# A change to a kernel

A Trainium2 kernel in Tile. Each change is traced through the code before it is run; then its result is given, and at the end why.

## The inputs

From the reference program:

~~~python
D_MODEL = 1024
BATCH = 1
SEQ = 1024
DEPTH = 1
D_MIX = D_MODEL
SB_HEAD_DIM = 64
SB_WIDTH = D_MIX // 2
SB_HEADS = SB_WIDTH // SB_HEAD_DIM
GDN_HEAD_DIM = 128
GDN_WIDTH = D_MIX - SB_WIDTH
GDN_HEADS = GDN_WIDTH // GDN_HEAD_DIM
CONV_WIDTH = 4
CHUNK = 64
BLOCK_Q = 128
EPS = 1e-6
IN_SPLITS = (SB_WIDTH, SB_WIDTH, SB_WIDTH, SB_WIDTH,
             GDN_WIDTH, GDN_WIDTH, GDN_WIDTH, GDN_WIDTH,
             GDN_HEADS, GDN_HEADS)
D_IN = sum(IN_SPLITS)
kernel_name = "hybrid_stickbreak_gated_deltanet_block"
_drawn_inputs = setup_inputs
def setup_inputs(seed: int = 0) -> dict:
    key = jax.random.key(seed)
    ks = jax.random.split(key, 10)
    f32 = jnp.float32
    x = jax.random.normal(ks[0], (BATCH, SEQ, D_MODEL), f32)
    norm1_w = 1.0 + 0.02 * jax.random.normal(ks[1], (DEPTH, D_MODEL), f32)
    w_in = jax.random.normal(ks[2], (DEPTH, D_MODEL, D_IN), f32) * D_MODEL ** -0.5
    sb_norm_w = 1.0 + 0.02 * jax.random.normal(ks[3], (DEPTH, SB_HEAD_DIM), f32)
    gdn_conv_w = jax.random.normal(ks[4], (DEPTH, CONV_WIDTH, 3 * GDN_WIDTH), f32) * CONV_WIDTH ** -0.5
    gdn_A_log = jnp.log(jax.random.uniform(ks[5], (DEPTH, GDN_HEADS), f32, 1.0, 16.0))
    dt = jnp.exp(jax.random.uniform(ks[6], (DEPTH, GDN_HEADS), f32, float(np.log(1e-3)), float(np.log(1e-1))))
    gdn_dt_bias = dt + jnp.log(-jnp.expm1(-dt))
    gdn_norm_w = 1.0 + 0.02 * jax.random.normal(ks[7], (DEPTH, GDN_HEAD_DIM), f32)
    w_out = jax.random.normal(ks[8], (DEPTH, D_MIX, D_MODEL), f32) * D_MIX ** -0.5
    final_norm_w = 1.0 + 0.02 * jax.random.normal(ks[9], (D_MODEL,), f32)
    return {"x": x, "norm1_w": norm1_w, "w_in": w_in, "sb_norm_w": sb_norm_w,
            "gdn_conv_w": gdn_conv_w, "gdn_A_log": gdn_A_log, "gdn_dt_bias": gdn_dt_bias,
            "gdn_norm_w": gdn_norm_w, "w_out": w_out, "final_norm_w": final_norm_w}
def setup_inputs(seed=0):
    import zlib
    import numpy as np
    out = dict(_drawn_inputs(seed))
    spreads = {}
    factors = {'norm1_w': 3.154, 'sb_norm_w': 6.45, 'gdn_norm_w': 7.69, 'final_norm_w': 2.846}
    for name, (base, spread) in spreads.items():
        noise = np.random.default_rng([zlib.crc32(name.encode()), seed]).standard_normal(out[name].shape)
        drawn = base * np.exp(spread * noise) if base else spread * noise
        out[name] = __import__('jax').numpy.asarray(drawn.astype(out[name].dtype))
    for name, factor in factors.items():
        out[name] = (out[name] * factor).astype(out[name].dtype)
    return out
~~~

## The kernel

This version passes the check below. Parts that the changes do not touch are left out, as marked.

~~~python
import heapq
from contextlib import ExitStack
import numpy as np
import concourse.bass as bass
import concourse.tile as tile
from concourse import mybir
from concourse.masks import make_identity
F32 = mybir.dt.float32
F32R = mybir.dt.float32r
I32 = mybir.dt.int32
AF = mybir.ActivationFunctionType
ALU = mybir.AluOpType
AX = mybir.AxisListType
P = 128
T = 1024
D = 1024
NB = T // P
NK = D // P
SBH = 8
SBD = 64
GH = 4
EPS = 1e-6
ORDER = "v0 G0 v1 G1 z0 k0 G2 k1 G3 k2 z1 k3 z2 z3 z4 z5 z6 z7".split()
WINDOWS = 3
OUT_WEIGHTS, DELTA, WEIGHTS, BANK, WINDOW, OUTPUT, RESULT, DECAYS = -1, 0, 2, 5, 10, 12, 20, 25
SAME = 130
HOPS = {"A": 145, "G": 75, "P": 197, "V": 130, "S": 900}
TO_PE = 70
PORT = 60
def _rsqrt(V, pool, y, a, n, tag):
    u = pool.tile([P, n], F32, tag=tag, name=tag) if pool else tag
    V.tensor_scalar(y.bitcast(I32), a.bitcast(I32), -0.5, float(0x5F3759DF), ALU.mult, ALU.add)
    for _ in range(3):
        V.scalar_tensor_tensor(u, y, -0.5, y, ALU.mult, ALU.mult)
        V.tensor_tensor(u, u, a, ALU.mult)
        r = V.scalar_tensor_tensor(y, u, 1.5, y, ALU.add, ALU.mult)
    return r
def _rsqrt1(V, y, a, h, u):
    V.tensor_scalar(y.bitcast(I32), a.bitcast(I32), -0.5, float(0x5F3759DF), ALU.mult, ALU.add)
    V.tensor_scalar(h, a, -0.5, None, ALU.mult)
    for _ in range(3):
        V.scalar_tensor_tensor(u, y, h, y, ALU.mult, ALU.mult)
        V.scalar_tensor_tensor(y, u, 1.5, y, ALU.add, ALU.mult)
# ... lines 44 to 55 left out
        self.reads, self.ops, self.before, self.prev = [], [], before, None
# ... lines 57 to 76 left out
        self.ck, self.pool, self.space, self.before = ck, pool, space, list(before)
        self.slots, self.all, self.last = {}, [], {}
    def tile(self, shape, dtype, name, tag=None, bufs=1):
        if tag is None:
            t = self.pool.tile(shape, dtype, name=name)
        else:
            t = self.pool.tile(shape, dtype, tag=tag, bufs=bufs, name=name)
        key = tag or name
        slots = self.slots.setdefault(key, [])
        before = list(self.before)
        if len(slots) == bufs:
            old = next((r for r in slots if r.idle(self.ck.now)), slots[0])
            slots.remove(old)
            before += old.ops
        r = Region(shape, self.space, before)
        r.prev = self.last.get(key)
        self.last[key] = r
        slots.append(r)
        self.all.append(r)
        self.ck.regions[t.tensor.name] = r
        return t
    def room(self, tag, bufs):
        slots = self.slots.get(tag, ())
# ... lines 100 to 102 left out
class Model:
# ... lines 104 to 111 left out
        self.held = {"V": 0.0, "G": 0.0}
        for e, real in engines.items():
            setattr(self, e, Recorder(self, e, real))
    def at(self, t, f, *args):
# ... lines 116 to 203 left out
    def start(self, eng):
# ... lines 205 to 216 left out
        if op.port:
            wait = max(0.0, self.held["G" if eng == "V" else "V"] - self.now)
# ... lines 219 to 229 left out
    def pull(self):
        if self.pe and not self.pe_busy and not self.pe[0].waits:
# ... lines 232 to 234 left out
            at = max(self.now, op.ready, self.pe_began + 0.834 * op.columns)
# ... lines 236 to 267 left out
    if eng == "V" and name in ("tensor_scalar", "tensor_copy") and outs[0].space != bass.MemoryType.PSUM and outs[0].shape[-1] % 2 == 0:
# ... lines 269 to 298 left out
            return 147 + (1.76 if args[0].tensor.name.startswith("sg") else 2.105) * n
# ... lines 300 to 305 left out
class Stream:
    def __init__(self, gen, prio, other):
        self.gen, self.prio, self.other = gen, prio, other
        self.waits, self.gate = [], None
    def ready(self, ck):
        if self.gate and not self.gate():
            return False
        return all(o.end is not None and o.end + HOPS[o.eng] + TO_PE <= ck.now for o in self.waits)
# ... lines 314 to 340 left out
def block(tc, xT_d, x_d, n1_d, wE_d, wQ_d, wC_d, conv_d, alog_d, dtb_d, mixw_d, wo_d, fnw_d, out_d):
    nc = tc.nc
    ck = Model({"V": nc.vector, "A": nc.scalar, "G": nc.gpsimd, "P": nc.tensor, "S": nc.sync})
    V, A, G, TE, S = ck.V, ck.A, ck.G, ck.P, ck.S
    with ExitStack() as top:
# ... lines 346 to 350 left out
        cst = open_pool("cst")
        dr = open_pool("dr", bass.MemoryType.DRAM)
# ... lines 353 to 356 left out
        pc = lambda: pst("pc", 1)
        pz = lambda: pst("pz", 4)
# ... lines 359 to 365 stand in the diff
        dtb = cst.tile([P, GH], F32, name="dtb")
        rstd = cst.tile([P, NB], F32, name="rstd")
        rs8 = cst.tile([P, NB], F32, name="rs8")
        ns8 = cst.tile([P, NB], F32, name="ns8")
        rbc = cst.tile([P, T], F32, name="rbc")
        make_identity(nc, ident)
        V.memset(step[:, 0:384], 0.0)
        rsg = cst.tile([P, GH, NB], F32, name="rsg")
        gsc = {n: cst.tile([P, GH, NB], F32, name=n) for n in ("beta", "cum", "eg", "neg", "egl", "kd")}
# ... lines 375 to 380 stand in the diff
        dt_s = dr.tile([GH, 2, P, 4, P], F32, name="dt_s")
        xd0 = dr.tile([16, 16], F32, name="xd0")
        xds = [dr.tile([32 * 1024 + 528], F32, name=f"xd{i}") for i in range(2)]
        at_ = open_pool("att", side="right")
        proj_ctx = top.enter_context(ExitStack())
        pr = open_pool("pr", side="right")
        px = open_pool("px", ctx=proj_ctx, side="right")
        xh = px.tile([P, NK, T], F32R, name="xh")
# ... lines 389 to 394 stand in the diff
            def load(self):
                ck.prio, prio = WEIGHTS, ck.prio
                for u in range(2):
                    r = pr.tile([P, 512], F32, tag="wer", bufs=2, name="wer")
                    S.dma_start(r, wE_d[self.e, :, u * 512:u * 512 + 512])
                    self.raw.append(r)
                ck.prio = prio
            def split(self):
                ck.prio, prio = WEIGHTS, ck.prio
                r = self.raw[len(self.hl)]
                h = pr.tile([P, 4, P], F32R, tag="weh", bufs=3, name="weh")
                l = pr.tile([P, 4, P], F32R, tag="wel", bufs=3, name="wel")
                hf = h.rearrange("p k e -> p (k e)")
                A.activation(hf, r, AF.Copy)
                G.tensor_tensor(l.rearrange("p k e -> p (k e)"), r, hf.bitcast(F32), ALU.subtract)
                self.hl.append((h, l))
                ck.prio = prio
        def mm3(out, lh, ll, rh, rl, start, stop):
            TE.matmul(out, lh, rh, start=start, stop=False)
            TE.matmul(out, lh, rl, start=False, stop=False)
            TE.matmul(out, ll, rh, start=False, stop=stop)
        def q_evac(pt, i, half):
            t = s0.tile([P, 2, 512], F32, tag="xr", bufs=8, name="xq")
            hi, lo = t[:, 0, :], t[:, 1, :]
            A.activation(hi.bitcast(F32R), pt, AF.Copy)
# ... lines 420 to 426 stand in the diff
        ga = sm[:, 384:448].rearrange("p (b e) -> p b e", e=8)
        xg, ab, ug, y1, y2, hn = [sm[:, 448 + 32 * i:480 + 32 * i].rearrange("p (h c) -> p h c", h=GH) for i in range(6)]
        gl, ssx, ux, ea = sm[:, 640:672], sm[:, 672:680], sm[:, 680:688], sm[:, 688:692]
        qp = [pp(), pp(), pz(), pc(), pz(), pz(), pz(), po()]
        for _ in range(8):
            TE.matmul(qp[7][:, 0:P], ident, ident, start=True, stop=True)
        for k in range(NK):
            w = s0.tile([P, 512], F32, tag="wcr", bufs=6, name="wq")
            wh = s0.tile([P, 512], F32R, tag="wqh", bufs=2, name="wqh")
            wl = s0.tile([P, 512], F32R, tag="wql", bufs=2, name="wql")
            xr = s0.tile([P, T], F32, tag="xr", bufs=8, name="xr")
            n = 1 if k else 2
            for u in range(n):
                hs, es = slice(u * 512, T // n + u * 512), slice(u * 256, 512 // n + u * 256)
                S.dma_start(xr[:, hs], xT_d[k * P:(k + 1) * P, hs])
                S.dma_start(w[:, es], wQ_d[:, k, es])
                if k == 0 and u == 0:
                    S.dma_start(n1, n1_d)
                A.activation(wh[:, es], w[:, es], AF.Copy)
                V.tensor_tensor(wl[:, es], w[:, es], wh[:, es].bitcast(F32), ALU.subtract)
                A.activation(xh[:, k, hs], xr[:, hs], AF.Copy, scale=n1[:, k:k + 1])
                V.scalar_tensor_tensor(xl[:, k, hs], xr[:, hs], n1[:, k:k + 1], xh[:, k, hs].bitcast(F32), ALU.mult, ALU.subtract)
            for j in (range(8) if k else (0, 2, 4, 6, 1, 3, 5, 7)):
                i, hs = j // 2, slice((j % 2) * 512, (j % 2) * 512 + 512)
                es = slice(i * P, (i + 1) * P)
                mm3(qp[j], wh[:, es], wl[:, es], xh[:, k, hs], xl[:, k, hs], k == 0, k == NK - 1)
        S.dma_start(alog, alog_d.partition_broadcast(P))
# ... lines 454 to 474 left out
        def v_evac(pt, b, col, h0):
            src = pt[:, col:col + 256].rearrange("p (h d) -> p h d", d=SBD)
            v2 = at_.tile([P, 4, 2, SBD], F32R, tag=("al", "ah")[b % 2], bufs=2, name="v2e")
# ... lines 478 to 481 left out
        G.affine_select(triu, ones, pattern=[[1, P]], compare_op=ALU.is_ge, fill=0.0, base=0, channel_multiplier=-1)
# ... lines 483 to 498 left out
        gd = open_pool("gd", ctx=gdn_ctx, before=s0.ops())
        xinv = gd.tile([P, 8, P], F32, name="xinv")
        xs = gd.tile([P, 8, 16], F32, name="xs")
        G.memset(xinv, 0.0)
        flags = {}
        gst = {}
# ... lines 505 to 529 left out
        def decays(me):
# ... lines 531 to 550 left out
            TE.matmul(gp[:, 0:n32], triu, hf, start=True, stop=True)
            TE.matmul(gp[:, n32:2 * n32], ones, hf, start=True, stop=True)
# ... lines 553 to 563 left out
            TE.transpose(ct[0:n32, 0:P], fl(cum), ident)
            TE.transpose(ct[0:n32, P:2 * P], fl(gsc["eg"]), ident)
            cs = at_.tile([P, 2 * P], F32, tag="al", bufs=2, name="cs")
            V.tensor_copy(cs[0:n32], ct[0:n32, 0:2 * P])
            S.dma_start(cum_s.rearrange("a h c j -> (h c) a j"), cs[0:n32].rearrange("p (a j) -> p a j", a=2))
            yield
            me.other = DECAYS
# ... lines 571 to 577 stand in the diff
                    A.activation(dt, dt, AF.Exp)
                    S.dma_start(dt_s[h, g], dt)
                    yield
            A.activation(gsc["beta"], ga[:, :, 0:4].rearrange("p c h -> p h c"), AF.Sigmoid)
            me.other = DELTA + 0.7
            flags["dec"] = True
        def k_evac(i):
            def evac(pt, half):
                hs = slice(half * 512, (half + 1) * 512)
                lo = pr.tile([P, 512], F32R, tag="kt", bufs=2, name="kt")
                kt = lo.bitcast(F32)
                first(V.tensor_tensor, kt, pt, rbc[:, hs], ALU.mult)
                hi = pr.tile([P, 512], F32R, tag="sqh", bufs=1, name="sqh")
                A.activation(hi, kt, AF.Copy)
                G.tensor_tensor(lo, kt, hi.bitcast(F32), ALU.subtract)
# ... lines 593 to 596 left out
        def z_evac(i):
            def evac(pt, half):
                hs = slice(half * 512, (half + 1) * 512)
                zt = pr.tile([P, 512], F32, tag="kt", bufs=2, name="zt")
                first(V.tensor_tensor, zt, pt, rbc[:, hs], ALU.mult)
                zs = pr.tile([P, 512], F32, tag="sqh", bufs=1, name="zs")
                A.activation(zs, zt, AF.Sigmoid)
                r = G.tensor_tensor(zt, zt, zs, ALU.mult)
                if i == NK - 1:
                    gate7.append(zt)
                    return r
# ... lines 608 to 617 stand in the diff
                pre = gd.tile([P, 515], F32, tag="pre", bufs=2, name="pre")
                if half == 0:
                    V.memset(pre[:, 0:3], 0.0)
                else:
                    V.tensor_copy(pre[:, 0:3], last[0][:, 512:515])
                last.append(pre)
                first(V.tensor_tensor, pre[:, 3:515], pt, rbc[:, half * 512:(half + 1) * 512], ALU.mult)
                ac = gd.tile([P, 512], F32, tag="ac", name="ac")
                first(A.activation, pt, pre[:, 0:512], AF.Copy, scale=wv[:, 0:1])
                for i in range(1, 4):
# ... lines 628 to 648 stand in the diff
                for n, (name, ok) in enumerate(todo):
                    if ok():
                        del todo[n]
                        if name[0] == "v":
                            return name, None
                        e = {"k": 0, "z": 16}.get(name[0])
                        e = 4 + 4 * int(name[2]) + int(name[1]) if name[0] == "G" else e + int(name[1])
# ... lines 656 to 659 left out
            def split(nxt, n):
                while nxt and nxt[1] and len(nxt[1].hl) < n:
                    nxt[1].split()
            nxt = take()
            split(nxt, 2)
            while nxt:
                name, cols = nxt
                if name[0] == "v":
                    nxt = take()
                    split(nxt, 2)
                    yield from values(int(name[1]))
                    continue
                fill.prio = 100
                for half in range(2):
                    hs = slice(half * 512, (half + 1) * 512)
                    yield lambda: ps.room("pp", 2)
                    pt = pp()
                    for k in range(NK):
                        n = 8 * half + k
                        if n == 2:
                            nxt = take()
                        if n == 8:
                            split(nxt, 1)
                        if n == 12:
                            split(nxt, 2)
                        h, l = cols.hl[k // 4]
                        mm3(pt, h[:, k % 4, :], l[:, k % 4, :], xh[:, k, hs], xl[:, k, hs], k == 0, k == NK - 1)
                        if k < NK - 1:
                            yield
                    if half == 0:
                        if name[0] == "G":
# ... lines 691 to 698 stand in the diff
                    nxt = take()
                    if nxt is None and todo:
                        yield lambda: any(ok() for _, ok in todo)
                        nxt = take()
                    split(nxt, 2)
            flags["proj"] = True
        def until(name):
            yield lambda: name in flags
            yield flags[name]
        def delta_pre():
            yield lambda: "v0" in flags
            yield from decays(pre)
# ... lines 711 to 725 stand in the diff
        def delta_scan():
            for h in range(GH):
                for g in range(2):
                    u = 2 * h + g
                    yield lambda: f"i{u}" in flags
                    yield from until(f"q{u}")
                    yield from gdn_chain(h, g)
# ... lines 733 to 748 stand in the diff
                    TE.transpose(tp[:, j * P:(j + 1) * P], kq[:, j, which, :], ident)
                for j in range(4):
                    A.activation(nkv[:, j, :], tp[:, j * P:(j + 1) * P], AF.Square, accum_out=ss[:, which, j:j + 1])
                sq = [("A", 250)] * 4
                if which == 0:
# ... lines 754 to 773 stand in the diff
                    c = 2 * i + j
                    TE.matmul(gpt[:, j * 256:(j + 1) * 256], kq[:, c, 0, :], kq[:, c, :, :].rearrange("p a t -> p (a t)"),
                              start=True, stop=True)
                gv = gpt.rearrange("p (j a t) -> p j a t", j=2, a=2)
                V.tensor_tensor(at[:, 2 * i:2 * i + 2, :], gv[:, :, 1, :], dt[:, 2 * i:2 * i + 2, :], ALU.mult)
                for j in range(2):
                    c = 2 * i + j
                    r = V.scalar_tensor_tensor(nm[:, c, :], gpt[:, j * 256:j * 256 + P], mr2b[:, c:c + 1], dt[:, c, :], ALU.mult, ALU.mult)
# ... lines 782 to 802 stand in the diff
            bdf = bd.rearrange("n k i -> n (k i)")
            br = gd.tile([P, 16, 32], F32, tag="br", name="br")
# ... lines 805 to 823 stand in the diff
            S.dma_start(nb.rearrange("p k i -> p (k i)")[:, 0:496], bdf[:, 16:512].unsqueeze(1).to_broadcast([32, 4, 496]))
            xa = gd.tile([P, 4, 32], F32, tag="tm", name="xa")
            S.dma_start(xa.rearrange("p r i -> p (r i)"), rows)
            xb = gd.tile([P, 16, 16], F32, tag="xb", name="xb")
            yield S.dma_start(xb.rearrange("p k i -> p (k i)"), xe.rearrange("(n u) f -> n (u f)", u=2).unsqueeze(1).to_broadcast([32, 4, 256]))
            def times(dst, left, right):
                for v in range(2):
                    t = pz().rearrange("p (r j k) -> p r j k", r=2, j=16)
# ... lines 832 to 842 stand in the diff
            wc = gd.tile([P, 8, 32], F32, tag="wc", name="wc")
            r = V.transpose(wc.rearrange("p c i -> p (c i)"), xc.rearrange("p c i -> p (c i)"))
            wy = gd.tile([P, 8, 64], F32, tag="br", name="wy")
            W = wy[0:64]
            G.memset(W[0:32, :, 32:64], 0.0)
# ... lines 848 to 850 left out
            quads = [slice(32 * q, 32 * q + 32) for q in range(4)]
            y1p = pz()
            yv = y1p[:, 0:256].rearrange("p (c i) -> p c i", c=8)
            for q in range(2):
                o = 64 * q
                for c in range(8):
                    TE.matmul(yv[o + 32:o + 64, c, :], nm(c, slice(o, o + 32), slice(o + 32, o + 64)), wc[o:o + 32, c, :], start=True, stop=True)
            y1 = gd.tile([P, 8, 32], F32, tag="yt", name="y1")
# ... lines 859 to 867 left out
            for q in range(2):
                o = 64 * q
                for c in range(8):
                    TE.matmul(xv[o:o + 32, c, :], y1[o + 32:o + 64, c, :], xc[o + 32:o + 64, c, :], start=True, stop=True)
            for c in range(8):
                TE.matmul(xv[32:64, c, :], xc[32:64, c, :], y1[32:64, c, :], start=True, stop=True)
            r = V.tensor_copy(W[32:64, :, 0:32], xv[32:64])
            for q in range(2):
                o = 64 * q
                V.tensor_copy(X[o:o + 32, :, o + 32:o + 64], xv[o:o + 32])
# ... lines 878 to 880 left out
            for c in range(8):
                TE.matmul(yv2[64:128, c, :], nm(c, slice(0, 64), slice(64, 128)), W[:, c, :], start=True, stop=True)
# ... lines 883 to 885 left out
            for c in range(8):
                TE.matmul(xv2[0:64, c, :], wy[64:128, c, :], X[64:128, c, 64:128], start=True, stop=True)
# ... lines 888 to 898 stand in the diff
                bank = pc()
                ks, tx = [bank[:, n * P:(n + 1) * P] for n in range(2)]
                if c == 0:
                    xc = nkv[:, 0, :]
                else:
                    TE.matmul(ks, kq[:, j, 0, :], s_prev, start=True, stop=True)
                    xc = gd.tile([P, P], F32, tag="xct", bufs=2, name="xct")
                    yield V.scalar_tensor_tensor(xc, ks, gsc["neg"][:, h, c:c + 1], nkv[:, j, :], ALU.mult, ALU.add)
                TE.matmul(tx, X[:, j, :], xc, start=True, stop=True)
                vr = gd.tile([P, P], F32, tag="vr", bufs=2, name="vr")
                r = None
                if c < NB - 1:
                    v2 = gd.tile([P, P], F32, tag="v2", bufs=2, name="v2")
                    r = V.tensor_scalar(v2, tx, r2k[:, j:j + 1], None, ALU.mult)
                t_vr = A.activation(vr, tx, AF.Copy, scale=r2b[:, j:j + 1])
                yield r
                if c < NB - 1:
                    ds = pz()[:, 0:P]
                    TE.matmul(ds, kn[:, j, :], v2, start=True, stop=True)
                    s_new = gd.tile([P, P], F32, tag="state", bufs=3, name="state")
                    if c == 0:
                        t_s = V.tensor_copy(s_new, ds)
                    else:
                        t_s = V.scalar_tensor_tensor(s_new, s_prev, gsc["egl"][:, h, c:c + 1], ds, ALU.mult, ALU.add)
# ... lines 923 to 925 left out
                def out(c=c, j=j, s_in=s_prev, vr=vr):
                    ob = pz()[:, 0:P]
                    if c > 0:
                        TE.matmul(ob, kq[:, j, 1, :], s_in, start=True, stop=False)
                    TE.matmul(ob, at[:, j, :], vr, start=(c == 0), stop=True)
                    oe = gd.tile([P, P], F32, tag="goe", bufs=2, name="goe")
# ... lines 932 to 935 left out
                pend.append(out)
                if c < NB - 1:
# ... lines 938 to 944 stand in the diff
            V.scalar_tensor_tensor(sso, sso, 1.0 / (P * P), t0, ALU.mult, ALU.mult)
            V.tensor_scalar(sso, sso, EPS, None, ALU.add)
            _rsqrt(V, gd, t0, sso, 4, "t0u")
            st["done"] = V.scalar_tensor_tensor(rsg[:, h, 4 * g:4 * g + 4], rq, P ** -0.5, t0, ALU.mult, ALU.mult)
        hd = {}
        ccs = []
        def attention():
            yield lambda: "sp" in flags
            for i in range(2):
                ccs.append(at_.tile([P, T + 1], F32, tag="cc", bufs=2, name="cc"))
                V.memset(ccs[i][:, T:T + 1], 0.0)
            for h in range(SBH):
                yield lambda: f"k{h // 2}" in flags
# ... lines 958 to 964 stand in the diff
                for t, src in ((q2, qk_s[i, :, r, :].rearrange("n d t -> d n t")), (kh, twice(qk_s[4 + i, 0])), (kl, twice(qk_s[4 + i, 1]))):
                    loads.append(S.dma_start(t.bitcast(F32), src.bitcast(F32)))
                S.dma_start(v2.bitcast(F32), v_s[:, :, h].rearrange("b s u d -> s b (u d)").bitcast(F32))
                hd[h] = (q2, kh, kl, v2)
                yield loads
                for w in range(4):
                    tok = f"w{w}"
                    yield lambda: busy[tok] == 0 and len([1 for v in busy if v[0] == "w" and busy[v]]) < WINDOWS
                    busy[tok] = 1
                    yield Stream(window(h, w, tok), 10 + 0.01 * (4 * h + w), WINDOW + 0.01 * (4 * h + w))
                    yield lambda: f"s{h}{w}" in flags
            yield lambda: f"e{SBH - 1}3" in flags
        def window(h, w, tok):
            q2, kh, kl, v2 = hd[h]
            sg2 = at_.tile([P, 2, 256 * (w + 1)], F32, tag=f"sg{w}", name="sg")
            prods = []
            for i in range(2):
                b = 2 * w + i
                end = (b + 1) * P
                sg = sg2[:, i, :]
                cc = ccs[i][:, T - end:T + 1]
                cuts = (0, 384, end) if end == 640 else (*range(0, end, 512), end)
                for s0, s1 in list(zip(cuts, cuts[1:]))[::-1]:
                    n = s1 - s0
                    z = pz()
                    TE.matmul(z[:, 0:n], q2[:, b * P:(b + 1) * P], kh[:, s0:s1], start=True, stop=False)
                    TE.matmul(z[:, 0:n], q2[:, b * P:(b + 1) * P], kl[:, s0:s1], start=False, stop=True)
                    A.activation(sg[:, s0:s1], z[:, 0:n], AF.Sigmoid, scale=rs8[:, b:b + 1])
                    A.activation(z[:, 0:n], z[:, 0:n], AF.Sigmoid, scale=ns8[:, b:b + 1])
                    own = step[:, 512 - n:512][:, ::-1] if s1 == end else step[:, 0:1].to_broadcast([P, n])
                    V.tensor_tensor_scan(cc[:, s0:s1][:, ::-1], z[:, 0:n][:, ::-1], own,
                                         0.0 if s1 == end else cc[:, s1:s1 + 1], ALU.mult, ALU.max)
                    if s0:
                        yield
                prods.append(G.tensor_tensor(sg[:, 0:end], sg[:, 0:end], cc[:, 1:end + 1], ALU.mult))
# ... lines 1000 to 1005 left out
            for j in range(w + 2):
                if j <= w:
# ... lines 1008 to 1011 left out
                    tp = pz()
                    for u, (s, i) in enumerate(blocks):
                        TE.transpose(tp[:, u * P:(u + 1) * P], sg2[:, i, s * P:(s + 1) * P], ident)
                    ah = at_.tile([P, 512], F32R, tag="ah", bufs=2, name="ah")
                    al = at_.tile([P, 512], F32R, tag="al", bufs=2, name="al")
                    A.activation(ah[:, 0:n * P], tp[:, 0:n * P], AF.Copy)
                    r = V.tensor_tensor(al[:, 0:n * P], tp[:, 0:n * P], ah[:, 0:n * P].bitcast(F32), ALU.subtract)
                    if j == w:
                        busy["T"] = 0
                        busy[tok] = 0
                    parts.append((ah, al, r))
                    yield
                if j == 0:
                    continue
                if j == 1:
                    yield lambda: busy["po"] == 0
                    busy["po"] = 1
                    ov = po()
                ah, al, r = parts[j - 1]
                yield r
                for s in (2 * (j - 1), 2 * (j - 1) + 1):
                    i0 = 0 if s <= 2 * w else 1
                    c = slice(256 * (s % 2), 256 * (s % 2) + (1 if i0 else 2) * P)
                    for m, t in enumerate((ah, al)):
                        TE.matmul(ov[:, i0 * P:256], v2[:, s, :], t[:, c], start=(s == 0 and m == 0), stop=(s == 2 * w + 1 and m == 1))
# ... lines 1037 to 1039 left out
            o2 = at_.tile([P, 256], F32, tag="o2", name="o2")
# ... lines 1041 to 1043 left out
            for i in range(2):
                TE.transpose(op[:, i * P:(i + 1) * P], o2[:, i * P:(i + 1) * P], ident)
            oe = at_.tile([P, 2, SBD], F32, tag="oe", bufs=2, name="oe")
            V.tensor_reduce(oe, op[:, 0:256].rearrange("p (i u d) -> p i d u", i=2, u=2), AX.X, ALU.add)
            flags[f"e{h}{w}"] = S.dma_start(o_s[2 * w:2 * w + 2, :, h * SBD:(h + 1) * SBD].rearrange("b t d -> t b d"), oe)
            yield
        wts = {}
# ... lines 1051 to 1057 stand in the diff
        def wo_split(k):
            w, pool = wts[k], pools[k // 4]
            wh, wl = [pool.tile([P, D], F32R, name=f"wo{n}{k}") for n in "hl"]
            A.activation(wh, w, AF.Copy, scale=mixw[:, k:k + 1])
            wts[k] = (wh, wl, V.scalar_tensor_tensor(wl, w, mixw[:, k:k + 1], wh.bitcast(F32), ALU.mult, ALU.subtract))
        def out_weights():
            yield lambda: "g" in flags
            gdn_ctx.close()
            pools[0] = open_pool("f0", before=gd.ops())
            flags["pool0"] = True
            yield lambda: "l0" in flags or f"e{SBH - 1}0" not in flags or "z3" not in flags
            for k in range(4):
                yield wo_raw(k)
                wo_split(k)
            flags["wo"] = True
            yield lambda: f"s{SBH - 1}3" in flags
            for k in (4, 5):
                wo_raw(k)
            yield lambda: "proj" in flags
            proj_ctx.close()
            pools[1] = open_pool("f1", before=px.ops(), side="right")
            for k in (6, 7):
                wo_raw(k)
            fnw = wts["fnw"] = pools[1].tile([P, D], F32, name="fnw")
            S.dma_start(fnw, fnw_d.partition_broadcast(P))
            flags["fnw"] = True
            for k in range(4, NK):
                wo_split(k)
            flags["wo2"] = True
# ... lines 1087 to 1112 left out
        def prepare():
            for b in range(NB):
# ... lines 1115 to 1123 left out
                for g in range(2):
# ... lines 1125 to 1131 left out
                    tp = pz()
# ... lines 1133 to 1148 left out
        def product():
            for b in range(NB):
# ... lines 1151 to 1161 left out
                for g, n, k in steps:
# ... lines 1163 to 1175 left out
                    if k == NK - 1:
                        V.tensor_tensor(y[:, hs], ys[n], xr[:, hs], ALU.add)
                        if last:
                            A.activation(xr[:, hs], y[:, hs], AF.Square, scale=D ** -0.5, accum_out=sy[:, n:n + 1])
                            G.tensor_tensor(y[:, hs], y[:, hs], wts["fnw"][:, hs], ALU.mult)
                            if n == 1:
                                V.scalar_tensor_tensor(sy[:, 0:1], sy[:, 0:1], EPS, sy[:, 1:2], ALU.add, ALU.add)
                    yield
                ry = pools[1].tile([P, 1], F32, tag="ry", bufs=2, name="ry")
                os_ = slice(b * P, (b + 1) * P)
                if last:
                    V.tensor_tensor(sy[:, 0:1], sy[:, 0:1], sy[:, 2:3], ALU.add)
# ... lines 1188 to 1192 left out
                else:
                    A.activation(xr, y, AF.Square, scale=D ** -0.5, accum_out=sy[:, 0:1])
                    V.tensor_scalar(sy[:, 0:1], sy[:, 0:1], EPS, None, ALU.add)
                    _rsqrt1(V, ry, sy[:, 0:1], sy[:, 1:2], sy[:, 2:3])
                    V.scalar_tensor_tensor(y, y, ry[:, 0:1], wts["fnw"], ALU.mult, ALU.mult)
                    S.dma_start(out_d[os_, :], y)
                flags[f"f{b}"] = True
        fill = Stream(projections(), 100, RESULT)
# ... lines 1201 to 1207 stand in the diff
            for a, b in zip(ops, ops[1:]):
                tc.add_manual_dep(b.ins, a.ins.name, order, reason="order")
def kernel(x, norm1_w, w_in, sb_norm_w, gdn_conv_w, gdn_A_log, gdn_dt_bias, gdn_norm_w, w_out, final_norm_w):
    import numpy as np
    import concourse.bacc as bacc
    from concourse.bass_utils import run_bass_kernel_spmd
    arrays = layout(x, norm1_w, w_in, sb_norm_w, gdn_conv_w, gdn_A_log, gdn_dt_bias, gdn_norm_w, w_out, final_norm_w)
    nc = bacc.Bacc("TRN2", target_bir_lowering=False, num_devices=1, dynamic_dma_scratch_size=1024)
    args = [nc.dram_tensor(n, a.shape, mybir.dt.from_np(a.dtype), kind="ExternalInput").ap() for n, a in arrays.items()]
    args.append(nc.dram_tensor("out", (T, D), F32, kind="ExternalOutput").ap())
# ... lines 1218 to 1220 left out
    return r.results[0]["out"].reshape(1, T, D)
def layout(x, norm1_w, w_in, sb_norm_w, gdn_conv_w, gdn_A_log, gdn_dt_bias, gdn_norm_w, w_out, final_norm_w):
# ... lines 1223 to 1225 left out
    w = np.asarray(w_in)[0].reshape(NK, P, -1)
# ... lines 1227 to 1236 left out
~~~

## The check

Each version is built for the chip and then run in the instruction-level simulator with its race detector on. The run must end, and the outputs must be finite and agree with the reference within bounds. A version can fail by a data race, a semaphore race, a deadlock, NaN or inf, wrong values, a read of memory that it has not written, or a refusal by the build. The simulator fills memory that was never written with NaN and refuses most reads of bytes that still belong to an earlier tile. Tile gives a tile its slot at its first write; tiles of one tag take their slots in the order in which the code first writes them, while other ready work may be reordered; a deadlock over slots is found when the kernel is built. The race detector takes semaphore waits and drains, with what follows from them, as order. Queue order serves between TensorE's matmuls and transposes, except in the row-tile case below; on another engine it does not order a compute instruction's write after an earlier compute instruction's read, whatever the distance. It also counts as data races, when nothing orders them, two engines on one PSUM bank and 32-partition quadrant, reads included; two matmuls from different row tiles of one tiling mode into one bank and quadrant; and two Pool instructions in which different Q7 cores both read or both write the same 16 partitions, the cores being counted from each operand's start partition. A wait on an engine's compute instruction covers its earlier compute instructions. Most reads of SBUF or PSUM bytes last written under another tensor's name are refused, padding included.

## Change 1, to the kernel above

~~~diff
--- before.py
+++ after.py
@@ -359,7 +359,6 @@
         po = lambda: pst("po", 1)
         step = cst.tile([P, 512], F32, name="step")
         ident = step[:, 384:512]
-        n1 = cst.tile([P, NK], F32, name="n1")
         conv = cst.tile([P, 12, 4], F32, name="conv")
         mixw = cst.tile([P, NK], F32, name="mixw")
         alog = cst.tile([P, GH], F32, name="alog")
@@ -375,6 +374,7 @@
         qk_s = dr.tile([8, 2, P, T], F32R, name="qk_s")
         v_s = dr.tile([NB, P, SBH, 2, SBD], F32R, name="v_s")
         gate_s = dr.tile([NK, P, T], F32, name="gate_s")
+        g_s = dr.tile([GH, 3, P, T], F32, name="g_s")
         o_s = dr.tile([NB, P, 512], F32, name="o_s")
         og_s = dr.tile([NB, P, GH, P], F32, name="og_s")
         cum_s = dr.tile([2, GH, NB, P], F32, name="cum_s")
@@ -389,6 +389,7 @@
         xl = px.tile([P, NK, T], F32R, name="xl")
         s0_ctx = top.enter_context(ExitStack())
         s0 = open_pool("s0", ctx=s0_ctx)
+        n1 = s0.tile([P, NK], F32, name="n1")
         class Columns:
             def __init__(self, e):
                 self.e, self.raw, self.hl = e, [], []
@@ -420,7 +421,7 @@
             V.tensor_tensor(lo.bitcast(F32R), pt, hi, ALU.subtract)
             S.dma_start(qk_s[i, :, :, half * 512:(half + 1) * 512].rearrange("a p t -> p a t").bitcast(F32), t)
         chl = []
-        for tag, bufs in (("kh", 1), ("kl", 1), ("q2", 1), ("v2a", 2), ("v2a", 2), ("cc", 2), ("cc", 2), ("sg3", 1)):
+        for tag, bufs in (("kh", 1), ("kl", 1), ("q2", 1), ("v2a", 1), ("sg1", 1), ("cc", 2), ("cc", 2), ("sg3", 1)):
             chl.append(at_.tile([P, 2, 520], F32R, tag=tag, bufs=bufs, name="chl"))
         sm = at_.tile([P, 768], F32, tag="sg2", name="sm")
         ones, triu, zero = [sm[:, i * P:(i + 1) * P] for i in range(3)]
@@ -571,7 +572,7 @@
             for h in range(GH):
                 for g in range(2):
                     hc = slice(4 * g, 4 * g + 4)
-                    dt = gd.tile([P, 4, P], F32, tag=("kn", "at", "nkv")[(2 * h + g) % 3], bufs=3, name="dt")
+                    dt = gd.tile([P, 4, P], F32, tag=("kn", "at", "nkv")[(2 * h + g) % 3], bufs=4, name="dt")
                     S.dma_start(dt, cum_s[0, h, hc].partition_broadcast(P))
                     G.tensor_tensor(dt, dt, cum[:, h, hc].unsqueeze(2).to_broadcast([P, 4, P]), ALU.subtract)
                     G.affine_select(dt, dt, pattern=[[0, 4], [1, P]], compare_op=ALU.is_ge, fill=-1e4, base=0, channel_multiplier=-1)
@@ -608,10 +609,6 @@
                 return S.dma_start(gate_s[i, :, hs], zt)
             return evac
         def g_evac(h, kind):
-            if kind == 1:
-                gst[h] = dict(kq=[])
-            if kind == 2:
-                gst[h]["vt"] = gd.tile([P, NB, P], F32, tag="vt", name="vt")
             wv = conv[:, 4 * kind + h, :]
             last = []
             def evac(pt, half):
@@ -628,21 +625,15 @@
                     first(V.scalar_tensor_tensor, ac if i == 3 else pt, pre[:, i:i + 512], wv[:, i:i + 1], pt, ALU.mult, ALU.add)
                 sg = pre[:, 0:512]
                 A.activation(sg, ac, AF.Sigmoid)
-                if kind == 1:
-                    gst[h]["kq"].append(gd.tile([P, 4, 2, P], F32, tag="kq", bufs=5, name="kq"))
-                if kind == 2:
-                    dst = gst[h]["vt"][:, 4 * half:4 * half + 4, :]
-                else:
-                    dst = gst[h]["kq"][half][:, :, 1 - kind, :]
-                return G.tensor_tensor(dst, ac.rearrange("p (c t) -> p c t", c=4),
-                                       sg.rearrange("p (c t) -> p c t", c=4), ALU.mult)
+                G.tensor_tensor(sg, ac, sg, ALU.mult)
+                return S.dma_start(g_s[h, kind, :, half * 512:half * 512 + 512], sg)
             return evac
         def projections():
             todo = []
             for step in ORDER:
                 if step[0] == "G":
                     h = int(step[1])
-                    todo += [(f"G{h}{kind}", (lambda h=h: h < 2 or f"i{2 * h - 4}" in flags)) for kind in (1, 0, 2)]
+                    todo += [(f"G{h}{kind}", lambda: True) for kind in (1, 0, 2)]
                 else:
                     todo.append((step, lambda: True))
             def take():
@@ -691,8 +682,6 @@
                             ev = g_evac(int(name[1]), int(name[2]))
                         else:
                             ev = {"k": k_evac, "z": z_evac}[name[0]](int(name[1]))
-                    if half and name[0] == "G" and name[1] > "1":
-                        yield lambda: f"c{2 * int(name[1]) - 4}" in flags
                     flags[name if half else name + ".0"] = ev(pt, half)
                     yield
                 if nxt is None:
@@ -711,15 +700,32 @@
             for h in range(GH):
                 for g in range(2):
                     u = 2 * h + g
-                    yield from until(f"G{h}2" if g else f"G{h}2.0")
-                    yield lambda: (u < 2 or f"i{u - 2}" in flags) and (u < 3 or f"c{u - 3}" in flags)
-                    if u > 2:
-                        yield flags[f"c{u - 3}"]
+                    yield from until(f"l{u}g")
                     yield from gdn_pre(h, g)
+        def delta_load():
+            yield lambda: "dec" in flags
+            for h in range(GH):
+                for g in range(2):
+                    u = 2 * h + g
+                    gst[h, g] = {}
+                    half = "" if g else ".0"
+                    yield lambda: u < 4 or f"c{u - 4}" in flags
+                    if u > 3:
+                        yield flags[f"c{u - 4}"]
+                    kq = gd.tile([P, 4, 2, P], F32, tag="kq", bufs=4, name="kq")
+                    ts = slice(512 * g, 512 * g + 512)
+                    loads = []
+                    for kind in (1, 0):
+                        yield lambda: f"G{h}{kind}{half}" in flags
+                        loads.append(S.dma_start(kq[:, :, 1 - kind, :], g_s[h, kind, :, ts].rearrange("p (c t) -> p c t", c=4)))
+                    gst[h, g].update(kq=kq)
+                    flags[f"l{u}g"] = loads
+                    yield lambda: f"G{h}2{half}" in flags and (u == 0 or f"q{u - 1}" in flags)
+                    vt = gd.tile([P, 4, P], F32, tag="vt", name="vt")
+                    flags[f"v{u}g"] = S.dma_start(vt.rearrange("p c t -> p (c t)"), g_s[h, 2, :, ts])
+                    gst[h, g].update(vt=vt)
         def delta_solve():
             for h in range(GH):
-                for g in range(2):
-                    yield from until(f"p{2 * h + g}")
                 yield from gdn_inv(h)
                 for g in range(2):
                     flags[f"i{2 * h + g}"] = True
@@ -733,16 +739,16 @@
                     flags[f"c{u}"] = gst[h, g]["done"]
             flags["g"] = True
         def gdn_pre(h, g):
-            st = gst[h, g] = {}
-            kq, vt = gst[h]["kq"][g], gst[h]["vt"]
+            st = gst[h, g]
+            kq = st["kq"]
             cs = slice(4 * g, 4 * g + 4)
-            kn = gd.tile([P, 4, P], F32, tag="kn", bufs=3, name="kn")
+            kn = gd.tile([P, 4, P], F32, tag="kn", bufs=4, name="kn")
             ss = gd.tile([P, 2, 4], F32, tag="ss", name="ss")
             cb = gd.tile([P, 4, P], F32, tag="cb", name="cb")
             S.dma_start(cb, cum_s[1, h, cs].partition_broadcast(P))
-            dt = gd.tile([P, 4, P], F32, tag="dt", bufs=2, name="dt")
+            dt = gd.tile([P, 4, P], F32, tag="dt", bufs=4, name="dt")
             S.dma_start(dt, dt_s[h, g])
-            nkv = gd.tile([P, 4, P], F32, tag="nkv", bufs=3, name="nkv")
+            nkv = gd.tile([P, 4, P], F32, tag="nkv", bufs=4, name="nkv")
             for which in range(2):
                 tp = pz()
                 for j in range(4):
@@ -754,20 +760,20 @@
                     V.tensor_copy(kn.rearrange("p c d -> p (c d)"), tp)
                     yield
             V.tensor_scalar(ss, ss, EPS, None, ALU.add)
-            rr = gd.tile([P, 2, 4], F32, tag="rr", bufs=3, name="rr")
+            rr = gd.tile([P, 2, 4], F32, tag="rr", bufs=4, name="rr")
             _rsqrt(V, gd, rr.rearrange("p a c -> p (a c)"), ss.rearrange("p a c -> p (a c)"), 8, "rru")
-            r2b = gd.tile([P, 4], F32, tag="r2b", bufs=3, name="r2b")
+            r2b = gd.tile([P, 4], F32, tag="r2b", bufs=4, name="r2b")
             V.tensor_tensor(r2b, rr[:, 0, :], rr[:, 0, :], ALU.mult)
             V.tensor_tensor(r2b, r2b, gsc["beta"][:, h, cs], ALU.mult)
             mr2b = gd.tile([P, 4], F32, tag="mr2b", name="mr2b")
             r = V.tensor_scalar(mr2b, r2b, -1.0, None, ALU.mult)
             nk = gd.tile([P, 4], F32, tag="nk", name="nk")
             V.tensor_tensor(nk, ss[:, 0, :], rr[:, 0, :], ALU.mult)
-            r2k = gd.tile([P, 4], F32, tag="r2k", bufs=3, name="r2k")
+            r2k = gd.tile([P, 4], F32, tag="r2k", bufs=4, name="r2k")
             V.tensor_tensor(r2k, r2b, gsc["kd"][:, h, cs], ALU.mult)
             yield r
             nm = dt
-            at = gd.tile([P, 4, P], F32, tag="at", bufs=3, name="at")
+            at = gd.tile([P, 4, P], F32, tag="at", bufs=4, name="at")
             for i in range(2):
                 gpt = pz()
                 for j in range(2):
@@ -782,21 +788,30 @@
                 yield
             st.update(kn=kn, rr=rr, r2b=r2b, r2k=r2k, nkv=nkv, nm=nm, at=at)
             flags[f"p{2 * h + g}"] = r
+            yield from until(f"v{2 * h + g}g")
+            vt = st["vt"]
             tp = pz()
             for j in range(4):
-                TE.transpose(tp[:, j * P:(j + 1) * P], vt[:, 4 * g + j, :], ident)
+                TE.transpose(tp[:, j * P:(j + 1) * P], vt[:, j, :], ident)
             for j in range(4):
                 A.activation(nkv[:, j, :], tp[:, j * P:(j + 1) * P], AF.Copy, scale=nk[:, j:j + 1])
             qg = kq[:, :, 1, :]
             flags[f"q{2 * h + g}"] = G.tensor_tensor(qg, qg, cb, ALU.mult)
             yield
+        def identities():
+            S.dma_start(xs.rearrange("p r i -> p (r i)"),
+                        xd0.rearrange("(g r) i -> g (r i)", g=2).unsqueeze(0).to_broadcast([64, 2, 128]))
         def gdn_inv(h):
-            nms = [gst[h, g]["nm"] for g in range(2)]
+            if h == 0:
+                identities()
+            nms = []
             nm = lambda c, rows, cols: nms[c // 4][rows, c % 4, cols]
             X = xinv
             bd = dr.tile([32, 32, 32], F32, tag="bd", bufs=2, name="bd")
             xd = xds[h % 2]
             for g in range(2):
+                yield from until(f"p{2 * h + g}")
+                nms.append(gst[h, g]["nm"])
                 for b in range(4):
                     bs = slice(32 * b, 32 * b + 32)
                     S.dma_start(bd.rearrange("(g c b) k i -> g c b k i", g=2, b=4)[g, :, b].rearrange("c k i -> k c i"), nms[g][bs, :, bs])
@@ -805,19 +820,19 @@
             bf = br.rearrange("p k i -> p (k i)")
             for u in range(2):
                 S.dma_start(bf[64 * u:64 * u + 64, 0:496], bdf[:, 528 * u:528 * u + 496].unsqueeze(1).to_broadcast([32, 2, 496]))
-            S.dma_start(xs.rearrange("p r i -> p (r i)"),
-                        xd0.rearrange("(g r) i -> g (r i)", g=2).unsqueeze(0).to_broadcast([64, 2, 128]))
-            V.memset(bf[:, 0:496:33], 1.0)
-            for i in range(1, 16):
+            for k in range(15):
+                n = 15 - k
                 tm = gd.tile([P, 8, 16], F32, tag="tm", name="tm")
-                V.tensor_tensor(tm[:, :, 0:i + 1], xs[:, :, 0:i + 1],
-                                br[:, 0:i + 1, i].unsqueeze(1).to_broadcast([P, 8, i + 1]), ALU.mult)
-                V.tensor_reduce(xs[:, :, i], tm[:, :, 0:i + 1], AX.X, ALU.add)
+                G.tensor_tensor(tm[:, :, 0:n], xs[:, :, k:k + 1].to_broadcast([P, 8, n]),
+                                br[:, k, k + 1:16].unsqueeze(1).to_broadcast([P, 8, n]), ALU.mult)
+                G.tensor_tensor(xs[:, :, k + 1:16], xs[:, :, k + 1:16], tm[:, :, 0:n], ALU.add)
             for u in range(2):
                 dst = xd[528 * u:528 * u + 32768].rearrange("(n g r i) -> n g r i", g=4, r=8, i=32)[:, 0:2, :, 0:16]
                 S.dma_start(dst, xs[64 * u:64 * u + 64])
             xe = dr.tile([64, P], F32, tag="xe", bufs=2, name="xe")
             S.dma_start(xe, xs[64:128].rearrange("p r i -> p (r i)"))
+            if h < GH - 1:
+                identities()
             xdn = xd[0:32768].rearrange("(n f) -> n f", f=1024)
             rows = xdn[:, 0:512].rearrange("n (g f) -> n g f", g=4)
             nb = gd.tile([P, 16, 32], F32, tag="br", name="nb")
@@ -832,11 +847,10 @@
                     V.tensor_tensor(t, left[:, 2 * v:2 * v + 2, 0:16].unsqueeze(2).to_broadcast([P, 2, 16, 16]),
                                     right[:, :, 0:16].rearrange("p k j -> p j k").unsqueeze(1).to_broadcast([P, 2, 16, 16]), ALU.mult)
                     r = V.tensor_reduce(dst[:, 2 * v:2 * v + 2, :], t, AX.X, ALU.add)
-                    yield
-                yield r
+                return r
             yx = gd.tile([P, 4, 16], F32, tag="yt", name="yx")
-            yield from times(yx, xa, nb)
-            yield from times(xa[:, :, 16:32], yx, xb)
+            times(yx, xa, nb)
+            times(xa[:, :, 16:32], yx, xb)
             S.dma_start(rows, xa.rearrange("p r i -> p (r i)"))
             xc = gd.tile([P, 8, 32], F32, tag="xc", name="xc")
             yield S.dma_start(xc, xd[0:32768].rearrange("(g c b r i) -> (b r) (g c) i", g=2, c=4, b=4, r=32, i=32))
@@ -888,11 +902,11 @@
             yield V.tensor_copy(X[0:64, :, 64:128], xv2[0:64])
         def gdn_chain(h, g):
             st = gst[h, g]
-            kq, kn, nkv, at = gst[h]["kq"][g], st["kn"], st["nkv"], st["at"]
+            kq, kn, nkv, at = st["kq"], st["kn"], st["nkv"], st["at"]
             r2b, r2k, rr = st["r2b"], st["r2k"], st["rr"]
             X = xinv[:, 4 * g:4 * g + 4, :]
             sso = gd.tile([P, 4], F32, tag="sso", name="sso")
-            s_prev = gst[h].get("state")
+            s_prev = gst[h, 0].get("state")
             pend = []
             for j in range(4):
                 c = 4 * g + j
@@ -938,7 +952,7 @@
                     s_prev = s_new
             yield t_vr
             yield pend.pop()()
-            gst[h]["state"] = s_prev
+            st["state"] = s_prev
             rq = rr[:, 1, :]
             t0 = gd.tile([P, 4], F32, tag="t0", name="t0")
             V.tensor_tensor(t0, rq, rq, ALU.mult)
@@ -958,7 +972,7 @@
                 kh = at_.tile([P, T], F32R, tag="kh", name="kh")
                 kl = at_.tile([P, T], F32R, tag="kl", name="kl")
                 q2 = at_.tile([P, T], F32R, tag="q2", name="q2")
-                v2 = at_.tile([P, NB, P], F32R, tag="v2a", bufs=2, name="v2a")
+                v2 = at_.tile([P, NB, P], F32R, tag="v2a", bufs=1, name="v2a")
                 i, r = h // 2, slice((h % 2) * 64, (h % 2) * 64 + 64)
                 loads = []
                 twice = lambda a: a[r, :].unsqueeze(1).to_broadcast([SBD, 2, T])
@@ -1051,7 +1065,7 @@
         pools = {}
         def wo_raw(k):
             pool, tag, bufs = ((pools[0], "wor", 1), (pools[0], "xr", 1), (pools[0], "mh", 1), (pools[0], "ml", 1),
-                               (at_, "v2a", 2), (at_, "kh", 1), (pools.get(1), "y", 2), (pools.get(1), "y", 2))[k]
+                               (at_, "v2a", 1), (at_, "kh", 1), (pools.get(1), "y", 2), (pools.get(1), "y", 2))[k]
             r = pool.tile([P, D], F32, tag=tag, bufs=bufs, name="wor")
             wts[k] = r
             return S.dma_start(r, wo_d[k * P:(k + 1) * P, :])
@@ -1201,7 +1215,7 @@
         pre = Stream(delta_pre(), 0.7, DELTA + 0.7)
         interleave(ck, lambda: ps.room("pz", 4),
                    [Stream(delta_scan(), 0, DELTA), Stream(delta_solve(), 0.5, DELTA + 0.5),
-                    pre, Stream(attention(), 9.995, WINDOW), Stream(out_weights(), 48, OUT_WEIGHTS), fill,
+                    pre, Stream(delta_load(), 0.4, DELTA + 0.4), Stream(attention(), 9.995, WINDOW), Stream(out_weights(), 48, OUT_WEIGHTS), fill,
                     Stream(mixed(), 49, OUTPUT), Stream(prepare(), 50, DELTA), Stream(product(), 101, DELTA)])
         order = mybir.DependencyInfo(mybir.DependencyClass.NoSync, mybir.DependencyReason.DATA)
         for ops in ck.order.values():
~~~

### Trace

1. Hunks in order.
 - `n1` ([P,8], 32 B) moves from `cst` to `s0`. A DRAM tile `g_s` appears.
 - `chl`: two `v2a` slots become one `v2a` and one `sg1`. Decay tiles use `bufs=4`.
 - `g_evac` writes `sg` in place and stores it to `g_s`; waits on `i`/`c` in `projections` go.
 - `delta_load` is new and fills `kq` (4 slots) and `vt` (1 slot). `gdn_pre` raises `kn`, `dt`, `nkv`, `at`, `rr`, `r2b`, `r2k` to 4.
 - `gdn_inv` waits for `p` inside, loads `xs` early, and substitutes on Pool. `times` loses its yields. `gdn_chain` takes state from `gst[h,0]`.
 - Attention's `v2a` goes from 2 to 1, and so does `wo_raw(4)`.

2. `n1`: `S.dma_start(n1, n1_d)` at k=0, u=0 precedes the first `scale=n1[:, k:k + 1]`. The printed readers all lie in the `for k in range(NK)` loop, before `gd` opens with `before=s0.ops()`. Closed on the printed lines.

3. Space, in bytes per partition.
 - `gd`: `kq` 5 to 4 gives -4096; `vt` 4096 to 2048 gives -2048; `kn`, `at`, `nkv` give +6144; `dt` gives +4096; three small tags give about +96. Sum about +4192.
 - `att`: one `v2a` slot goes, sized by `chl` at 2*520*4 = 4160; `sg1` grows from 2*512*4 = 4096 to 4160. Sum -4096. `cst` gives -32.
 - Net about +64. The whole total cannot be formed from the printed lines, so no finding rests on it.

4. `g_evac`: for half 0, `sg = pre[:, 0:512]` is overwritten by `G.tensor_tensor(sg, ac, sg, ALU.mult)`. Does half 1 then copy spoiled bytes? It reads `last[0][:, 512:515]`, outside 0:512. With `pre` at two slots, the next use waits for the store. Operands are SBUF, legal on Pool. `g_s` is a Tile DRAM tile, so its reader follows its writer by dependency.

5. `delta_load` by hand.
 - u=0: waits `dec`, then `G01.0` and `G00.0`, two DMAs filling both halves of dim 2 of `kq`; `l0g` set; then `G02.0`, `vt`.
 - u=1: needs `G01`, `G00`, then `G02` and `q0`; `q0` is set after the transposes of `vt` 0 are written, so the single slot can turn.
 - u=4: waits `c0`; slot 0 of `kq`, `kn`, `at`, `nkv` and `dt` was last read by chain 0, and inversion 0 came before it. u=7 waits `c3`, likewise.
 - No cycle: `c0` needs `i0`, which needs `p0` and `p1`, and neither needs u=4. `delta_pre` needs `l{u}g`, and `gst[h, g]` exists by then.

6. Decay tiles: eight over `("kn","at","nkv")` give 3, 3 and 2; `bufs=4` agrees with `gdn_pre`. Their last access is the store to `dt_s`, so the later tiles get slots.

7. Pool substitution. `br[p,k,i]` sits at 32k+i; the largest read is k=14, i=15, which is 463, below the 496 filled. At k=0, n=15, columns 1..15 gain xs[0]*br[0,j]; at k=7, n=8; at k=14, n=1. Column k is final when it is used, the same sum as the old dot with diagonal 1. All operands start at partition 0 and span 128, so each core keeps its own 16 partitions. Identity columns come from `identities()`; the reload for the next head follows both stores of `xs` in the text, so Tile orders it. The writer of `xd0` is left out; whether it precedes the first `identities()` does not show.

8. State: g=0 finds no `state` in `gst[h, 0]`; its end stores one, and g=1 reads it. Right. The wait guarding `xinv` against the previous head is in left-out lines, if present; nothing is rested on it.

9. `times` without yields takes two `pz` tiles per call, four in all, each consumed by the next `tensor_reduce` on the same engine. Slots turn.

10. Attention with one `v2a`. Head h+1 does `v2 = at_.tile(..., tag="v2a", bufs=1)` and `S.dma_start(v2...)` after `s{h}3`. Has window (h,3) emitted its reads `TE.matmul(ov..., v2[:, s, :], ...)` by then? The setting of `s{h}{w}` is left out. The printed surroundings point to an early one: `WINDOWS` allows three open windows although attention waits for each `s` before starting the next, which has force only if `s` comes before the window's tail; `kh`, `kl` and `q2` have one slot while `v2a` had two, and only `v2` is read in the tail.

11. Follow that reading. The new `v2` gets its slot only when the old one's last reader, at w=3 the matmuls of s up to 7, is done. Those come later in the emission than the DMA. The ending lines, `tc.add_manual_dep(b.ins, a.ins.name, order, reason="order")` for every consecutive pair of an engine, fix the SP order, so every later SP DMA stands behind this one.

12. Does the tail of (h,3) need a later SP DMA? It needs PE, ScalarE and VectorE in their fixed orders. Between the DMA and the last `ov` matmul lie five transpose rounds, with DELTA work ahead of WINDOW work. That work includes `TE.transpose` of `kq` after its `g_s` load, `V.tensor_tensor` on `dt` after `dt_s`, the inversion's DRAM round trips, and `kt` reuse after a `qk_s` store. One such instruction ahead of a tail instruction closes a ring: v2(h+1) DMA waits for ov(h,3), which follows X in its queue; X waits for SP DMA Y, which stands behind the v2(h+1) DMA. There are seven head changes, and this change adds more SP loads. With two slots the DMA of head h+1 waited only for head h-1.

13. `wo_raw(4)` shows the same shape: after `s73` it takes `v2a`, now head 7's own slot, and loads of `prepare` may stand behind it. `chl` in `sg1` is milder: the first `sg` of window 1 comes after attention has already reused `kh` and `kl`, which held other `chl` tiles.

14. Weighing: the GDN path, the Pool recurrence and the new waits hold up on the printed lines. The one fault met is the single `v2a` slot under a fixed SP order, which would be found as a slot deadlock at build, before any value is computed. It rests on an unseen place for `s{h}{w}` and on the model's interleaving, so it is likely rather than certain. The forecast is a deadlock; should it pass, the riskiest new access is that `v2` load.

Verdict before the run: it deadlocks (chance of passing: 38 in 100).

### Result

The version deadlocked.

~~~text
DeadlockException: Deadlock detected!
Tile v2a_3564 (needed by I-3568, InstDMACopy from kernel.py::254) is waiting for a slot of tag 'v2a' (without tag= or offset=, a tile's tag is its name) of pool 'att' (bufs=1); all of that tag's slots are held by v2a_2847.
Tile goe_3636 (needed by I-3637, InstActivation from kernel.py::254) is waiting for a slot of tag 'goe' (without tag= or offset=, a tile's tag is its name) of pool 'gd' (bufs=2); all of that tag's slots are held by goe_3580, goe_3622.
If the tiles on a line above must be live at the same time, raise bufs= for their tag or give some of them another tag.
  line 1232, in kernel: with tile.TileContext(nc, schedule_with_timeline_sim=True) as tc:
~~~

## Trying a fix

Steps 10 to 12 found it: `v2a_3564` wants the only slot, held by `v2a_2847`; the second line's `goe_3636`, behind `goe_3580` and `goe_3622`, likely waits for stores queued behind that load. The repair restores two slots, paid for by two guarded `dt` slots.

~~~diff
--- before.py
+++ after.py
@@ -422,5 +422,5 @@
             S.dma_start(qk_s[i, :, :, half * 512:(half + 1) * 512].rearrange("a p t -> p a t").bitcast(F32), t)
         chl = []
-        for tag, bufs in (("kh", 1), ("kl", 1), ("q2", 1), ("v2a", 1), ("sg1", 1), ("cc", 2), ("cc", 2), ("sg3", 1)):
+        for tag, bufs in (("kh", 1), ("kl", 1), ("q2", 1), ("v2a", 2), ("v2a", 2), ("cc", 2), ("cc", 2), ("sg3", 1)):
             chl.append(at_.tile([P, 2, 520], F32R, tag=tag, bufs=bufs, name="chl"))
         sm = at_.tile([P, 768], F32, tag="sg2", name="sm")
@@ -702,4 +702,5 @@
                     u = 2 * h + g
                     yield from until(f"l{u}g")
+                    yield lambda: u < 2 or f"i{u - 2}" in flags
                     yield from gdn_pre(h, g)
         def delta_load():
@@ -747,5 +748,5 @@
             cb = gd.tile([P, 4, P], F32, tag="cb", name="cb")
             S.dma_start(cb, cum_s[1, h, cs].partition_broadcast(P))
-            dt = gd.tile([P, 4, P], F32, tag="dt", bufs=4, name="dt")
+            dt = gd.tile([P, 4, P], F32, tag="dt", bufs=2, name="dt")
             S.dma_start(dt, dt_s[h, g])
             nkv = gd.tile([P, 4, P], F32, tag="nkv", bufs=4, name="nkv")
@@ -969,9 +970,9 @@
                 V.memset(ccs[i][:, T:T + 1], 0.0)
             for h in range(SBH):
-                yield lambda: f"k{h // 2}" in flags
+                yield lambda: f"k{h // 2}" in flags and (h < 2 or f"e{h - 2}3" in flags)
                 kh = at_.tile([P, T], F32R, tag="kh", name="kh")
                 kl = at_.tile([P, T], F32R, tag="kl", name="kl")
                 q2 = at_.tile([P, T], F32R, tag="q2", name="q2")
-                v2 = at_.tile([P, NB, P], F32R, tag="v2a", bufs=1, name="v2a")
+                v2 = at_.tile([P, NB, P], F32R, tag="v2a", bufs=2, name="v2a")
                 i, r = h // 2, slice((h % 2) * 64, (h % 2) * 64 + 64)
                 loads = []
@@ -1066,5 +1067,5 @@
         def wo_raw(k):
             pool, tag, bufs = ((pools[0], "wor", 1), (pools[0], "xr", 1), (pools[0], "mh", 1), (pools[0], "ml", 1),
-                               (at_, "v2a", 1), (at_, "kh", 1), (pools.get(1), "y", 2), (pools.get(1), "y", 2))[k]
+                               (at_, "v2a", 2), (at_, "kh", 1), (pools.get(1), "y", 2), (pools.get(1), "y", 2))[k]
             r = pool.tile([P, D], F32, tag=tag, bufs=bufs, name="wor")
             wts[k] = r
@@ -1085,5 +1086,5 @@
                 wo_split(k)
             flags["wo"] = True
-            yield lambda: f"s{SBH - 1}3" in flags
+            yield lambda: f"s{SBH - 1}3" in flags and f"e{SBH - 2}3" in flags
             for k in (4, 5):
                 wo_raw(k)
~~~

From head 2 on, each `v2a` load now reuses the slot of a head whose last window is already emitted, so the fixed queue order holds no future reader ahead of it. In the GDN phase `att` regains 4096 bytes and `dt` gives 4096 back, the failing total. The `i{u - 2}` wait keeps a `dt` load behind the inversion that reads its slot. Remaining risks are a hidden fault in the Pool recurrence or its `xd0` reload, and left-out waits. Chance of passing: 72 in 100.

The patched version passed the check.

The run confirms that the patched order builds and the values hold in the simulator; it was not run on a chip. The patch cures the fault, and guards `wo_raw(4)` in the same way, though no run showed that load to fail. "holds no future reader ahead of it" is the wrong way round: the harm is a reader emitted after the load. It gives up the single `v2a` slot and the four-deep `dt`, so `gdn_pre` again waits for the previous head's inversion. No run tested the `e` waits alone. The tie from `goe` to queued stores is a guess at left-out lines.

## Why change 1 failed

The rule is that, where each queue's order is fixed, a load that takes a slot must not stand ahead of anything that the slot's last reader still needs. Emitting the load after that reader is enough. The need for a free slot comes from the message, and the fixed order from `tc.add_manual_dep`. Before the change `bufs=2` protected these lines: the load for head h+1 waited only for head h-1, whose tail was evidently emitted by then.

On a chip. The build stops while the instructions are being ordered, so no program exists and nothing reaches a chip.

The trace in hindsight. The forecast was right, by the right slot. Steps 10 to 12 decided it; the place of `s{h}{w}` was inferred, and the second edge, `goe`, was not named.

Step 5 is false in saying that `dt` "was last read by chain 0": `gdn_chain` does not read `dt`; its last readers are in `gdn_inv`, through `nm`. The conclusion stands. Step 12 is false in "five transpose rounds": `if j <= w` gives four at w=3. It also lists `kt` reuse as DELTA work, but `k_evac` and `z_evac` run in `projections()`, whose stream `fill` is made with `RESULT`.

The `qk_s` store in step 12, the `prepare` loads in step 13 and the `xd0` writer in step 7 rest on left-out lines. The result fits step 10, but the place where `s{h}{w}` is set is in left-out lines, so it was not seen. The patched version gives step 13's `wo_raw(4)` two slots and a wait for `e63`. The Pool recurrence of step 7 passed.

To carry over. When a change takes slots from a tag in a kernel that fixes each queue's order, check that the load that reuses a slot is emitted after the old tile's last reader, or else that nothing this reader needs, directly or through other queues, stands behind the load.
